# A change to a kernel

A Trainium2 kernel in Tile. Each change is traced through the code before it is run; then its result is given, and at the end why.

## The inputs

From the reference program:

~~~python
D_MODEL = 1024
BATCH = 1
SEQ = 256
DEPTH = 2
N_A_LAYERS = (DEPTH + 1) // 2
N_B_LAYERS = DEPTH - N_A_LAYERS
GDN_HEADS = 8
GDN_HEAD_DIM = 128
GDN_WIDTH = GDN_HEADS * GDN_HEAD_DIM
GDN_CONV = 4
GDN_CHUNK = 64
NSA_HEADS = 16
NSA_GROUPS = 4
NSA_HPG = NSA_HEADS // NSA_GROUPS
NSA_HEAD_DIM = 64
NSA_WIDTH = NSA_HEADS * NSA_HEAD_DIM
CMP_BLOCK = 32
CMP_STRIDE = 16
CMP_HIDDEN = 2 * NSA_HEAD_DIM
SEL_BLOCK = 64
TOP_N = 16
WINDOW = 512
Q_BLOCK = 128
N_BRANCHES = 3
N_KV_PARTS = 2 * N_BRANCHES
REL_BUCKETS = 32
REL_MAX_DIST = 128
MOE_GROUPS = 4
MOE_EXPERTS_PER_GROUP = 4
MOE_EXPERTS = MOE_GROUPS * MOE_EXPERTS_PER_GROUP
MOE_TOP_K = 2
MOE_HIDDEN = 256
DEEPNORM_ALPHA = (2 * DEPTH) ** 0.25
DEEPNORM_BETA = (8 * DEPTH) ** -0.25
LN_EPS = 1e-5
NORM_EPS = 1e-6
NEG_INF = -1e30
HEAD_DIM = 64
A_Q_HEADS = 8
A_KV_HEADS = 2
WINDOW_2 = 128
B_HEADS = 8
WIN_ROWS = 8
WIN_COLS = 16
QCOLS = 16
KCOLS = QCOLS + WIN_COLS
C_Q_HEADS = 8
C_KV_HEADS = 2
A_Q = A_Q_HEADS * HEAD_DIM
def setup_inputs(seed=0):
    out = dict(first_inputs(seed))
    for name, value in second_inputs(seed + 1).items():
        if name != "x":
            out[name + "_2"] = value
    return out
def setup_inputs(seed=0):
    import zlib
    import numpy as np
    out = dict(_drawn_inputs(seed))
    spreads = {}
    factors = {'gdn_norm_w': 8.0,
     'cmp_k_pos': 8.0,
     'cmp_v_pos': 3.503,
     'ln_mix_g': 2.679,
     'ln_ffn_g': 3.301,
     'moe_b_grp': 5.711,
     'moe_b_rt': 8.0,
     'ffn1_norm_2': 4.687,
     'mix_norm_2': 8.0,
     'sink_a_2': 8.0,
     'rpb_b_2': 4.922,
     'qnorm_c_2': 8.0,
     'knorm_c_2': 8.0,
     'ffn2_norm_2': 4.97,
     'final_norm_2': 2.734}
    for name, (base, spread) in spreads.items():
        noise = np.random.default_rng([zlib.crc32(name.encode()), seed]).standard_normal(out[name].shape)
        drawn = base * np.exp(spread * noise) if base else spread * noise
        out[name] = jnp.asarray(drawn.astype(out[name].dtype))
    for name, factor in factors.items():
        out[name] = (out[name] * factor).astype(out[name].dtype)
    return out
~~~

## The kernel

This version passes the check below. Parts that the changes do not touch are left out, as marked.

~~~python
import math
from contextlib import ExitStack
import numpy as np
import concourse.bass as bass
import concourse.tile as tile
from concourse import mybir
F32 = mybir.dt.float32
F32R = mybir.dt.float32r
I32 = mybir.dt.int32
AF = mybir.ActivationFunctionType
OP = mybir.AluOpType
AX = mybir.AxisListType
PSUM = bass.MemoryType.PSUM
D = 1024
KB = 8
T = 256
# ... lines 17 to 20 left out
CAP = 64
# ... lines 22 to 25 left out
_o = 48
for _e in range(1, 17):
    if _e < 16:
        MOE_GU[_e] = _o
        _o += 32
    if _e > 1:
        MOE_DN[_e - 1] = _o
        _o += 16
VEC = {}
for _i, _n in enumerate(["lmg0", "lmb0", "lfg0", "lfb0", "lmg1", "lmb1", "lfg1", "lfb1",
                         "f1n0", "mxn0", "f2n0", "f1n1", "mxn1", "f2n1", "fin"]):
    VEC[_n] = 8 * _i
NVEC = 120
class K:
    def __init__(s, nc, tc, I, ctx):
        s.nc, s.tc, s.I = nc, tc, I
        pool = lambda name, bufs, **k: ctx.enter_context(tc.tile_pool(name=name, bufs=bufs, **k))
        s.cp = pool("const", 1)
        s.ring = pool("ring", 4)
        s.hp = pool("hres", 1)
        s.xp = pool("xsplit", 1)
        s.sp = pool("small", 2)
        s.dp = pool("dram", 1, space=bass.MemoryType.DRAM)
        s.ps = pool("ps", 5, space=PSUM)
        s.pg = pool("pg", 3, space=PSUM)
        s.W = I["W"]
        s.chunk = 0
        s.raws = []
        s.groups = []
        s.stops = [2 * c for c in (MOE_AT[0], MOE_AT[0] + 48, MOE_AT[1], MOE_AT[1] + 48, I["W"].shape[0])]
        s.cur = None
        s.split_by = lambda g: "AV"
        s.ngroup = 0
        s.ahead = 2
        s.clock = 0
        s.queue = []
        s.pump = None
        s.ones = s.cp.tile([128, 128], F32, name="ones")
        nc.gpsimd.memset(s.ones, 1.0)
        s.mhalf = s.cp.tile([128, 3], F32, name="mhalf")
        nc.gpsimd.memset(s.mhalf, -0.5)
    def consts(s):
        s.ident = s.const("ident", [128, 128])
        s.vecs = s.const("vecs", [128, NVEC])
    def const(s, name, shape, pool=None, eng=None):
        t = (pool or s.cp).tile(shape, F32, name="c_" + name)
        (eng or s.nc.scalar).dma_start(t, s.I[name])
        return t
    def table(s, name):
        s.tc.keep_in_program_order(s.nc.scalar.preload_act_table_set(name))
    def bank(s, big=False):
        return (s.pg if big else s.ps).tile([128, 512], F32, name="bankg" if big else "bank")
    def later(s, n, fn):
        s.queue.append((s.clock + n, fn))
    def tick(s):
        s.clock += 1
        due = [q for q in s.queue if q[0] <= s.clock]
        s.queue = [q for q in s.queue if q[0] > s.clock]
        for _, fn in due:
            fn()
        if s.pump is not None:
            s.pump()
    def flush(s):
        while s.queue:
            s.clock += 1
            due = [q for q in s.queue if q[0] <= s.clock]
            s.queue = [q for q in s.queue if q[0] > s.clock]
            for _, fn in due:
                fn()
    @staticmethod
    def pipeline(units, lags):
        for n in range(len(units) + lags[-1]):
            for i, lag in enumerate(lags):
                if 0 <= n - lag < len(units):
                    units[n - lag][i]()
            yield
    def load(s):
        while len(s.raws) < RAW - 1 and s.chunk < 2 * s.W.shape[0]:
            c, half = divmod(s.chunk, 2)
            r = s.ring.tile([128, 1024], F32, name="wraw", bufs=RAW)
# ... lines 106 to 114 stand in the diff
            wl = s.ring.tile([128, 1024], F32R, name="wl")
            by = s.split_by(s.ngroup)
            s.ngroup += 1
            if by[0] == "A":
                nc.scalar.activation(wh, r, AF.Copy)
            else:
# ... lines 121 to 133 stand in the diff
            s.cur = [s.groups.pop(0), 0]
            s.fill()
        (wh, wl), b = s.cur
        assert b + n <= 8
        s.cur[1] = b + n
        sl = slice(b * 128, (b + n) * 128)
        return wh[:, sl], wl[:, sl]
    def mm3(s, out, w, x, start, stop, **k):
        (wh, wl), (xh, xl) = w, x
        mm = s.nc.tensor.matmul
        mm(out, wh, xh, start=start, stop=False, **k)
        mm(out, wh, xl, start=False, stop=False, **k)
        mm(out, wl, xh, start=False, stop=stop, **k)
    def tile1(s, kbs, x, N, tick=True, mid=False):
        ps = s.bank(True)
        for kb in range(kbs):
            s.mm3(ps[:, :N], s.nb(), x(kb), kb == 0, kb == kbs - 1)
            if mid and kb == kbs // 2 - 1:
                s.tick()
        if tick:
            s.tick()
        return ps[:, :N]
    def linear(s, mts, kbs, x, N):
        for mt in mts:
            yield mt, s.tile1(kbs, x, N)
    def rsqrt(s, x, n, mul, eps, out=None):
        v = s.nc.vector
        P = x.shape[0]
        a = s.sp.tile([128, n], F32, name="rs_a%d" % n)[:P]
        if n <= 3:
            y = s.sp.tile([128, n], F32, name="rs_y%d" % n)[:P]
            v.tensor_scalar(a, x, mul, eps, op0=OP.mult, op1=OP.add)
            s.nc.gpsimd.tensor_tensor(y, a, s.mhalf[:P, :n], op=OP.pow)
            return y
        t = s.sp.tile([128, n], F32, name="rs_t%d" % n)[:P]
        i = s.sp.tile([128, n], I32, name="rs_i%d" % n)[:P]
        y = out if out is not None else s.sp.tile([128, n], F32, name="rs_y%d" % n)[:P]
        v.tensor_scalar(a, x, mul, eps, op0=OP.mult, op1=OP.add)
        v.tensor_scalar(i, a.bitcast(I32), 1, None, op0=OP.arith_shift_right)
        v.tensor_scalar(y.bitcast(I32), i, -1.0, float(0x5f3759df), op0=OP.mult, op1=OP.add)
        for _ in range(3):
            v.tensor_mul(t, y, y)
            v.scalar_tensor_tensor(t, t, -0.5, a, op0=OP.mult, op1=OP.mult)
            v.scalar_tensor_tensor(y, t, 1.5, y, op0=OP.add, op1=OP.mult)
        return y
    def rows(s, out, col, w=128):
        s.nc.tensor.transpose(out, col.to_broadcast([w, 128]), s.ident[:w, :w])
    def split(s, x, h, l, eng=None):
        s.nc.scalar.activation(h, x, AF.Copy)
        s.nc.vector.tensor_sub(l, x, h.bitcast(F32))
    def vec(s, name, kb):
        return s.vecs[:, VEC[name] + kb:VEC[name] + kb + 1]
    def residual_norm(s, tiles_, h, g, b, alpha=ALPHA, meta=None):
        nc = s.nc
        V, A, G, PE = nc.vector, nc.scalar, nc.gpsimd, nc.tensor
        r = h[:, :, :T]
        two = lambda x: x.unsqueeze(1).to_broadcast([128, 2, T])
        pb, pv = s.bank(), s.bank()
        cm = s.np.tile([128, T], F32, name="ln_c", bufs=1)
        a1 = s.np.tile([128, 2, T], F32, name="ln_a1", bufs=1)
        a2 = s.np.tile([128, 2, T], F32, name="ln_a2", bufs=1)
        n = [0]
        def total(m):
            PE.matmul(pb[:, :T], s.ones, r[:, m], start=m == 0, stop=m == 3)
        def sums(x, i, last=False):
            for t in range(2):
                PE.matmul(pv[:, 2 * i + t:2 * i + t + 1], x[:, t * 128:(t + 1) * 128], s.ones[:, 0:1],
                          start=n[0] == 0, stop=last, skip_group_check=True)
                n[0] += 1
        def squares(k, w):
            sq = s.np.tile([128, 2, T], F32, name="ln_sq", tag="ln_sq")[:, :w]
            A.activation(sq, r[:, k:k + w], AF.Square)
            return sq
        def halfway():
            A.activation(cm, pb[:, :T], AF.Copy, scale=2.0 / D)
            for k in (4, 6):
                if alpha == 1.0:
                    (V if k == 4 else G).tensor_sub(r[:, k:k + 2], r[:, k:k + 2], two(cm))
                else:
                    V.scalar_tensor_tensor(r[:, k:k + 2], r[:, k:k + 2], alpha, two(cm), op0=OP.mult, op1=OP.subtract)
            for k in (0, 2):
                V.tensor_sub(r[:, k:k + 2], r[:, k:k + 2], two(cm))
# ... lines 216 to 221 stand in the diff
            ps = ps.rearrange("p (a b) -> p a b", a=w)
            if m < 4:
                V.scalar_tensor_tensor(rm, rm, alpha, ps, op0=OP.mult, op1=OP.add)
                for k in range(m, m + w):
                    s.later(1, lambda k=k: total(k))
                if m + w == 4:
                    s.flush()
                    halfway()
                continue
            V.tensor_add(rm, rm, ps)
            if m + w == 6:
                q = squares(4, 2)
                V.tensor_add(a1, a1, r[:, 4:6])
                V.tensor_add(a1[:, 0], a1[:, 0], a1[:, 1])
                G.tensor_add(a2, a2, q)
                V.tensor_add(a2[:, 0], a2[:, 0], a2[:, 1])
            elif m >= 6:
                q = squares(m, w)
                f1, f2 = r[:, m], q[:, 0]
                if w == 2:
                    f1 = a1[:, 1]
                    V.tensor_add(f1, r[:, 6], r[:, 7])
                    V.tensor_add(f2, f2, q[:, 1])
# ... lines 245 to 270 stand in the diff
        for k in range(0, KB, 2):
            y = s.np.tile([128, 2, T], F32, name="ln_y", tag="ln_sq")
            for sl in ([slice(0, 1), slice(1, 2)] if k == 0 else [slice(0, 2)]):
                w = sl.stop - sl.start
                row = lambda o: pr[:, o:o + T].unsqueeze(1).to_broadcast([128, w, T])
                V.tensor_mul(y[:, sl], r[:, k + sl.start:k + sl.stop], row(0))
                V.tensor_sub(y[:, sl], y[:, sl], row(T))
                for j in range(sl.start, sl.stop):
                    kb = k + j
                    gv, bv = s.vec(g, kb), s.vec(b, kb)
                    if meta is None:
                        A.activation(xh[:, kb, :T], y[:, j], AF.Identity, scale=gv, bias=bv)
                        A.activation(r[:, kb], y[:, j], AF.Identity, scale=gv, bias=bv)
                        V.tensor_sub(xl[:, kb, :T], r[:, kb], xh[:, kb, :T].bitcast(F32))
                    else:
                        (G if j else V).tensor_scalar(h[:, kb, 16:], y[:, j], gv, bv, op0=OP.mult, op1=OP.add)
                        A.copy(h[:, kb, :16], meta[:, kb])
        return h if meta is not None else (h, xh, xl)
    def gdn(s):
        nc, I, tc = s.nc, s.I, s.tc
        V, A, G, PE = nc.vector, nc.scalar, nc.gpsimd, nc.tensor
        f4 = lambda t: t.rearrange("p a b -> p (a b)")
        with ExitStack() as ctx:
            one = ctx.enter_context(tc.tile_pool(name="gdn", bufs=1))
            two = ctx.enter_context(tc.tile_pool(name="gdn2", bufs=2))
            s.table("natural_log_exp_and_others")
            h = s.hp.tile([128, KB, 272], F32, name="h")
            xh = s.xp.tile([128, KB, 272], F32R, name="xh", tag="xh")
            xl = s.xp.tile([128, KB, 272], F32R, name="xl", tag="xl")
            for k in range(0, KB, 2):
                A.dma_start(h[:, k:k + 2, :T], I["xT"][:, k:k + 2])
            s.fill()
            wab = s.const("w_ab", [128, KB, 16], one)
            rowsb = one.tile([128, 16], F32, name="gdn_rows")
            A.dma_start(rowsb, I["gdn_rows"].to_broadcast([128, 16]))
            gmask = s.const("gmask", [128, 4, 128], one)
            conv = s.const("conv", [128, 24, 4], one)
            gneg = s.const("gneg", [128, 128], one)
            gm1 = s.const("gm1", [128, 2, 128], one)
            bdm = s.const("bdm", [128, 8], one)
            normw = s.const("normw", [128, 1], one)
            s.consts()
            for k in range(0, KB, 2):
                s.split(h[:, k:k + 2, :T], xh[:, k:k + 2, :T], xl[:, k:k + 2, :T])
            X = lambda kb: (xh[:, kb, :T], xl[:, kb, :T])
            tile_ = lambda: s.tile1(KB, X, T, mid=True)
            at = lambda n, fn: s.later(n - s.clock, fn)
            c3 = lambda t: t.rearrange("p (t c) -> p t c", t=2)
            tl = lambda n: one.tile([128, 16], F32, name=n)
            ta, e, u, g, beta = tl("g_ta"), tl("g_e"), tl("g_u"), tl("g_g"), tl("g_beta")
            bc = lambda a: a.unsqueeze(1).to_broadcast([128, 2, 8])
            gc, ngc, kd, egc = tl("gc"), tl("ngc"), tl("kd"), tl("egc")
            dtot = one.tile([128, 2, 16], F32, name="dtot")
            E = one.tile([128, 8, 2, 128], F32, name="E", tag="E")
            def decay_in():
                ps = s.bank()
                for t in range(2):
                    for kb in range(KB):
                        PE.matmul(ps[:, t * 16:t * 16 + 16], h[:, kb, t * 128:(t + 1) * 128], wab[:, kb],
                                  start=kb == 0, stop=kb == KB - 1)
                pv = ps[:, :32].rearrange("p (t c) -> p t c", t=2)
                V.tensor_add(c3(ta), pv[:, :, 0:8], bc(rowsb[:, 0:8]))
                ab = tl("g_ab")
                A.activation(ab, ta, AF.Abs)
                A.activation(e, ab, AF.Exp, scale=-1.0)
                A.activation(c3(beta), pv[:, :, 8:16], AF.Exp, scale=-1.0)
                ea = one.tile([128, 8], F32, name="g_ea")
                A.activation(ea, rowsb[:, 8:16], AF.Exp)
                V.tensor_scalar(u, e, 1.0, None, op0=OP.add)
                lnu, d, ru = tl("g_lnu"), tl("g_d"), tl("g_ru")
                A.activation(lnu, u, AF.Ln)
                V.tensor_scalar(d, u, 1.0, None, op0=OP.subtract)
                V.tensor_sub(d, e, d)
                V.reciprocal(ru, u)
                V.tensor_mul(d, d, ru)
                V.tensor_add(lnu, lnu, d)
                V.scalar_tensor_tensor(lnu, ta, 0.0, lnu, op0=OP.max, op1=OP.add)
                V.scalar_tensor_tensor(c3(g), c3(lnu), -1.0, bc(ea), op0=OP.mult, op1=OP.mult)
                V.tensor_scalar(beta, beta, 1.0, None, op0=OP.add)
                V.reciprocal(beta, beta)
            def decays():
# ... lines 352 to 355 left out
                V.tensor_scalar(ngc, pc[:, 0:16], -1.0, None, op0=OP.mult)
# ... lines 357 to 360 left out
            def decay_rows(hh):
                pg = s.bank()
                for j in range(2):
                    for t in range(2):
                        c = t * 8 + hh + j
                        o = (j * 2 + t) * 128
                        s.rows(pg[:, o:o + 128], gc[:, c:c + 1])
                        V.scalar_tensor_tensor(E[:, hh + j, t], pg[:, o:o + 128], ngc[:, c:c + 1], gneg,
                                               op0=OP.add, op1=OP.add)
# ... lines 370 to 381 left out
            def conv_taps(m, ps, c=None):
                c = two.tile([128, T], F32, name="g_conv", bufs=3) if c is None else c
                A.activation(c, ps, AF.Identity, scale=conv[:, m, 3:4])
                for j in range(1, 4):
                    V.scalar_tensor_tensor(c[:, j:], ps[:, :T - j], conv[:, m, 3 - j:4 - j], c[:, j:],
                                           op0=OP.mult, op1=OP.add)
                return c
            silu = lambda out, x: tc.keep_in_program_order(A.activation(out, x, AF.Silu))
            def sumsq(x, dst, hd, when):
                sq = two.tile([128, T], F32, name="g_sq", bufs=3)
                G.tensor_mul(sq, x, x)
# ... lines 393 to 409 left out
            def key_a(hd):
                pb = s.bank()
                for t in range(2):
                    s.rows(pb[:, t * 128:(t + 1) * 128], rkb[:, t * 8 + hd:t * 8 + hd + 1])
                kbs[hd] = two.tile([128, T], F32, name="g_kb", bufs=3)
                V.tensor_mul(kbs[hd], fm[:, hd], pb[:, :T])
            def key_b(hd):
# ... lines 417 to 422 left out
                for t in range(2):
                    c = t * 8 + hd
                    sl = slice(t * 128, (t + 1) * 128)
                    V.scalar_tensor_tensor(kkT[:, hd, t], pk[:, sl], rk[:, c:c + 1], E[:, hd, t],
                                           op0=OP.mult, op1=OP.mult)
# ... lines 428 to 435 left out
            G.memset(Ti, 0.0)
            G.memset(f4(Ti)[:, 0:256:17], 1.0)
            def invert():
# ... lines 439 to 444 left out
                with tc.high_priority(offset=400):
# ... lines 446 to 458 left out
                    for q in range(4):
                        for dst, src, eng in ((Tbd, Tc, V), (Xbd, Xc, G if q % 2 else V)):
# ... lines 461 to 465 left out
            q4 = lambda: two.tile([128, 4, 128], F32, name="g_q4", bufs=10)
            def merge_m(q, lv):
                um = q4()
                G.tensor_mul(um, kk16[:, q * 4:q * 4 + 4], gm1[:, lv].unsqueeze(1).to_broadcast([128, 4, 128]))
# ... lines 470 to 497 left out
            def query_scale():
                s.rsqrt(pssq[:, :16], 16, 1.0, 1e-6, out=rq)
                V.tensor_scalar(rq, rq, 128.0 ** -0.5, None, op0=OP.mult)
            def query_a(hd):
                pb = s.bank()
                for t in range(2):
                    s.rows(pb[:, t * 128:(t + 1) * 128], rq[:, t * 8 + hd:t * 8 + hd + 1])
                    s.rows(pb[:, 256 + t * 128:384 + t * 128], egc[:, t * 8 + hd:t * 8 + hd + 1])
                qn = fm[:, 8 + hd]
                V.tensor_mul(qn, qn, pb[:, :T])
                qe = kbs[hd] = two.tile([128, T], F32, name="g_kb", bufs=3)
                V.tensor_mul(qe, qn, pb[:, T:])
            def query_b(hd):
                pb = s.bank()
                for t in range(2):
# ... lines 513 to 515 left out
                    V.scalar_tensor_tensor(qkT[:, hd, t], pb[:, sl], rk[:, c:c + 1], E[:, hd, t],
                                           op0=OP.mult, op1=OP.mult)
# ... lines 518 to 529 left out
            def scan_v(gr, n):
                t, c = divmod(n, 2)
                pr = slice(c * 64, c * 64 + 64)
# ... lines 533 to 539 left out
                if n:
                    for i in range(4):
                        PE.matmul(pvn[gr][pr, i * 128:(i + 1) * 128], nwT[:, gr * 4 + i, t, pr], St[gr, n][:, i],
                                  start=False, stop=True, skip_group_check=True)
                V.tensor_copy(f4(vn[gr, t][pr]), pvn[gr][pr, :])
            def scan_s(gr, n):
                t, c = divmod(n - 1, 2)
                pr = slice(c * 64, c * 64 + 64)
                pS = s.bank()
                St[gr, n] = q4()
                for i in range(4):
                    PE.matmul(pS[:, i * 128:(i + 1) * 128], kdec[pr, gr * 4 + i, t], vn[gr, t][pr, i], start=True, stop=True)
                if n == 1:
                    V.tensor_copy(f4(St[gr, n]), pS)
                else:
                    for i in range(4):
                        c_ = t * 8 + gr * 4 + i
                        V.scalar_tensor_tensor(St[gr, n][:, i], St[gr, n - 1][:, i], dtot[:, c, c_:c_ + 1],
                                               pS[:, i * 128:(i + 1) * 128], op0=OP.mult, op1=OP.add)
# ... lines 559 to 581 left out
            def out_a(hd):
                pb = s.bank()
                for t in range(2):
                    c_ = t * 4 + hd % 4
                    s.rows(pb[:, t * 128:(t + 1) * 128], ro[hd // 4][:, c_:c_ + 1])
                V.scalar_tensor_tensor(oT[:, hd], oT[:, hd], normw, pb[:, :T], op0=OP.mult, op1=OP.mult)
            def out_b(hd):
                G.tensor_mul(oT[:, hd], oT[:, hd], sz[:, hd])
# ... lines 590 to 646 left out
            s.flush()
            return s.residual_norm(s.linear(range(8), KB, lambda kb: (oh[:, kb, :T], ol[:, kb, :T]), T), h,
                                   "lmg0", "lmb0")
    def moe(s, layer, h, xh, xl):
        nc, I, tc = s.nc, s.I, s.tc
        V, A, G, PE = nc.vector, nc.scalar, nc.gpsimd, nc.tensor
        f2 = lambda t: t.rearrange("p a b -> p (a b)")
        first = MOE_AT[layer]
        meta = s.const("metaT", [128, KB, 16]) if layer == 1 else None
        with ExitStack() as ctx:
            one = ctx.enter_context(tc.tile_pool(name="moe%d" % layer, bufs=1))
            two = ctx.enter_context(tc.tile_pool(name="moe2%d" % layer, bufs=2))
# ... lines 659 to 690 left out
            def route():
# ... lines 692 to 702 left out
                V.scalar_tensor_tensor(p2_, o1, -2.0, p, op0=OP.mult, op1=OP.add)
# ... lines 704 to 723 left out
            def places():
# ... lines 725 to 730 left out
                pv = pp[:, 0:32].rearrange("p (t e) -> p t e", t=2)
                V.scalar_tensor_tensor(posm, pv, 1.0, mask, op0=OP.add, op1=OP.mult)
                V.tensor_scalar(posm, posm, -1.0, None, op0=OP.add)
# ... lines 734 to 741 left out
                V.scalar_tensor_tensor(gover, posm, float(CAP), gate, op0=OP.is_ge, op1=OP.mult)
# ... lines 743 to 748 left out
            def slot_gates_out():
                pv = pgc[:CAP, 2:32].rearrange("p (e b) -> p e b", b=2)
                for b in range(2):
                    V.reduce_sum(gcol[b * CAP:(b + 1) * CAP, 1:16], pv, axis=AX.X)
            XT = one.tile([128, 2, 2, D], F32R, name="m_xt", tag="m_xt")
# ... lines 754 to 760 left out
            def gather(q, kb):
# ... lines 762 to 765 left out
                for part in range(2):
                    for t in range(2):
                        PE.matmul(pg[:, part * w:(part + 1) * w], XT[:, t, part, kb * 128:(kb + 1) * 128],
                                  f2(OH[:, t, 3 * q + 1:3 * q + 4]), start=t == 0, stop=t == 1)
# ... lines 770 to 797 left out
            def gate_rows(gate_, e):
                pgt = s.bank()
                for t in range(2):
                    s.rows(pgt[:, t * 128:(t + 1) * 128], gate_[:, t, e:e + 1])
                return pgt[:, :T].unsqueeze(1).to_broadcast([128, 2, T])
            def dense_hidden(pg, pu, gr=None):
                sg = one.tile([128, 2, T], F32, name="m_sg")
                hh = two.tile([128, 2, T], F32R, name="m_hh", bufs=1)
                hl = two.tile([128, 2, T], F32R, name="m_hl", bufs=1)
                A.activation(f2(sg), pg, AF.Silu)
                if gr is not None:
                    V.tensor_mul(sg, sg, gr)
                V.tensor_mul(f2(sg), f2(sg), pu)
# ... lines 811 to 830 left out
            for m in range(0, 8, 2):
                y = two.tile([128, 2, T], F32, name="m_y0", tag="m_gu")
                V.tensor_mul(y, py0[m // 2].rearrange("p (a b) -> p a b", a=2), gr)
                V.scalar_tensor_tensor(h[:, m:m + 2, :T], h[:, m:m + 2, :T], ALPHA, y, op0=OP.mult, op1=OP.add)
# ... lines 835 to 853 left out
            def selector(e):
                pb = s.bank()
                for t in range(2):
                    s.rows(pb[:, t * 128:(t + 1) * 128], posm[:, t, e:e + 1])
                Sel[e] = two.tile([128, T], F32R, name="m_sel", bufs=8)
                V.tensor_scalar(Sel[e], pb[:, :T], slotp, None, op0=OP.is_equal)
            def hidden(e):
# ... lines 861 to 865 left out
                A.activation(f2(sg), pt[:, :2 * CAP], AF.Silu)
                V.tensor_mul(f2(sg), f2(sg), pt[:, 2 * CAP:4 * CAP])
                s.split(sg, hd[:, :, :CAP], hd[:, :, CAP:])
                HDs[e] = hd
            def down(e):
# ... lines 871 to 878 left out
                for b in range(2):
                    yh = two.tile([128, 512], F32R, name="m_yh%d" % b, bufs=4 + b)
                    yl = two.tile([128, 512], F32R, name="m_yl%d" % b, bufs=4 + b)
                    A.activation(yh, py[b], AF.Copy, scale=gc)
                    V.scalar_tensor_tensor(yl, py[b], gc, yh.bitcast(F32), op0=OP.mult, op1=OP.subtract)
# ... lines 884 to 956 left out
            def last():
# ... lines 958 to 961 left out
            return s.residual_norm(last(), h, "lfg%d" % layer,
                                   "lfb%d" % layer, 1.0, meta)
    def nsa(s, h, xh, xl):
        nc, I = s.nc, s.I
        V, A, G, PE = nc.vector, nc.scalar, nc.gpsimd, nc.tensor
        X = lambda kb: (xh[:, kb, :T], xl[:, kb, :T])
        with ExitStack() as ctx:
            one = ctx.enter_context(s.tc.tile_pool(name="nsa", bufs=1))
            two = ctx.enter_context(s.tc.tile_pool(name="nsa2", bufs=2))
# ... lines 971 to 973 left out
            G.tensor_add(TB[:, :, 0], TB[:, :, 0], caus.unsqueeze(1).to_broadcast([128, 16, 128]))
# ... lines 975 to 977 left out
            for c in range(2):
                G.tensor_add(cb[:, c], cb[:, c], cmask[:, c].unsqueeze(1).to_broadcast([128, 16, 16]))
# ... lines 980 to 988 left out
            for j in range(2):
                G.memset(KP[j][:, 4], 0.0)
# ... lines 991 to 1005 left out
            def hidden(j):
# ... lines 1007 to 1014 left out
                G.memset(hd, 0.0)
                A.activation(hd[:, :, 0:15], pcv[:, 0:4], AF.Silu, bias=hb)
                hid[j] = hd
            def compressed():
# ... lines 1019 to 1023 left out
                for gp in range(2):
                    hr = one.tile([128, 4, 32], F32, name="n_hr%d" % gp)
                    V.tensor_copy(hr, hid[1][:, 2 * gp:2 * gp + 2].rearrange("p a b -> p (a b)").unsqueeze(1).to_broadcast([128, 4, 32]))
                    pv = s.bank()
                    PE.matmul(pv[:, :64], hr.rearrange("p a b -> p (a b)"), w2[:, 1], start=True, stop=True)
                    V.tensor_mul(VB[:, gp], pv[:, :64].unsqueeze(1).to_broadcast([128, 8, 64]),
                                 bdm.unsqueeze(2).to_broadcast([128, 8, 64]))
            sg = one.tile([128, 2, 16, 3], F32, name="n_sg")
            def gates():
# ... lines 1033 to 1039 left out
                V.tensor_scalar(sgf, sgf, 1.0, None, op0=OP.add)
# ... lines 1041 to 1054 left out
            def cmp_softmax(gp):
                pcs = [s.bank() for _ in range(2)]
                for c in range(2):
                    for half in range(2):
                        for j in range(4):
                            pr = slice(half * 64, half * 64 + 64)
                            o = (c * 4 + j) * 16
                            PE.matmul(pcs[half][:, o:o + 16], Q[pr, 4 * gp + j, c * 128:(c + 1) * 128], KC[pr, gp],
# ... lines 1063 to 1078 left out
                V.tensor_scalar(sm[:, 0], sm[:, 0], rv, None, op0=OP.mult)
# ... lines 1080 to 1087 left out
            def unit(j, c):
# ... lines 1089 to 1091 left out
                def scores():
                    P = st["P"] = two.tile([128, 2, 2, 256], F32, name="n_p", bufs=4)
                    mx = two.tile([128, 2, 2], F32, name="n_mx")
                    sm = two.tile([128, 2, 2], F32, name="n_sm")
                    for half in range(2):
                        pr = slice(half * 64, half * 64 + 64)
                        pq = s.bank()
                        rhs = KA[pr, gp] if c else KA[pr, gp, :, 1]
                        PE.matmul(pq[:, :2 * nk], Q[pr, j, c * 128:(c + 1) * 128],
                                  rhs.rearrange("p a b c -> p (a b c)") if c else rhs, start=True, stop=True)
                        tb = TB[:, 2 * j + half].rearrange("p a b -> p (a b)")[:, :nk]
                        for br in range(2):
                            V.tensor_tensor_reduce(P[:, half, br, :nk], pq[:, br * nk:(br + 1) * nk], tb, 1.0, -3e38,
                                                   op0=OP.add, op1=OP.max, accum_out=mx[:, half, br:br + 1])
                        V.tensor_scalar(mx[:, half], mx[:, half], -1.0, None, op0=OP.mult)
# ... lines 1107 to 1111 left out
                    for half in range(2):
                        for br in range(2):
                            p = P[:, half, br, :nk]
                            (G if half and br else V).tensor_scalar(p, p, sm[:, half, br:br + 1], None, op0=OP.mult)
                def turn():
                    P = st["P"]
                    for half in range(2):
# ... lines 1119 to 1123 left out
                        PT = st[half] = two.tile([128, 512], F32, name="n_pt", bufs=4)
                        (A.copy if half else V.tensor_copy)(PT[:, :2 * nk], pt[:, :2 * nk])
                def values():
                    if c == 0:
                        po[j] = s.bank()
                    for half in range(2):
                        pr = slice(half * 64, half * 64 + 64)
                        o = po[j][pr, c * 128:(c + 1) * 128]
# ... lines 1132 to 1166 left out
    def open_second(s, ctx):
        nc, I = s.nc, s.I
        s.p2 = ctx.enter_context(s.tc.tile_pool(name="second", bufs=1))
# ... lines 1170 to 1188 left out
    def rms_tile(s, st, h, kb, g, adder=None):
# ... lines 1190 to 1199 left out
        else:
            sq = s.p2.tile([128, L], F32, name="sq", bufs=4)
# ... lines 1202 to 1205 left out
        else:
            xh, xl = st["xh"], st["xl"]
            nc.scalar.activation(xh[:, kb], h[:, kb], AF.Copy, scale=gv)
            nc.vector.scalar_tensor_tensor(xl[:, kb], h[:, kb], gv, xh[:, kb].bitcast(F32), op0=OP.mult,
# ... lines 1210 to 1215 left out
    def rms_rows(s, st):
        rs = s.rsqrt(st["ss"][:, :3], 3, 1.0 / D, 1e-6)
        pb = s.bank()
        for b, o in enumerate((0, 128, 144)):
            s.rows(pb[:, o:o + 128], rs[:, b:b + 1])
        rb = s.p2.tile([128, L], F32, name="rb", bufs=2)
        s.nc.vector.tensor_copy(rb, pb[:, :L])
        return rb
    def ffn(s, l, k, st, h, nxt):
        nc, I = s.nc, s.I
        V, A, G = nc.vector, nc.scalar, nc.gpsimd
        with ExitStack() as ctx:
            one = ctx.enter_context(s.tc.tile_pool(name="ffn%d%d" % (l, k), bufs=1))
            two = ctx.enter_context(s.tc.tile_pool(name="ffn2%d%d" % (l, k), bufs=3))
# ... lines 1230 to 1234 left out
            for j in range(22):
# ... lines 1236 to 1243 left out
                G.tensor_mul(g, g, u)
                s.split(g, hh[:, j], hl[:, j])
            st = {}
            for m, ps in s.linear(range(8), 22, lambda kb: (hh[:, kb], hl[:, kb]), L):
                V.scalar_tensor_tensor(h[:, m], ps, 0.5, h[:, m], op0=OP.mult, op1=OP.add)
                s.rms_tile(st, h, m, nxt)
        return st
    def mixer(s, l, st, h, bt, nxt):
        nc, I = s.nc, s.I
        V, A, G, PE = nc.vector, nc.scalar, nc.gpsimd, nc.tensor
        with ExitStack() as ctx:
            one = ctx.enter_context(s.tc.tile_pool(name="mx%d" % l, bufs=1))
            two = ctx.enter_context(s.tc.tile_pool(name="mx2%d" % l, bufs=2))
# ... lines 1257 to 1260 left out
            f2 = lambda t: t.rearrange("p a b -> p (a b)")
            NP = 6
            Pb = [one.tile([128, LP], F32, name="x_p%d" % i) for i in range(NP)]
            for p in Pb:
                G.memset(p[:, L:], 0.0)
            pn = [0]
            gain = one.tile([128, 4, L], F32, name="x_gain")
            for i in range(4):
                V.tensor_scalar(gain[:, i], s.ropeC[:, i % 2], s.qkn[:, l, i:i + 1], None, op0=OP.mult)
# ... lines 1270 to 1278 left out
            O = [two.tile([128, 2, 4, L], F32R, name="x_o", bufs=3) for _ in range(3)]
            def to_tokens(ps, dst):
                v = two.tile([128, LP], F32, name="x_v")
                G.memset(v[:, L:], 0.0)
# ... lines 1283 to 1289 left out
            def rope(ps, out, rot, cos, sin, sc=None, sq=None):
                x = two.tile([128, L], F32, name="x_x")
                if sc is None:
                    V.tensor_mul(x, ps, rb)
                else:
                    V.scalar_tensor_tensor(x, ps, sc, rb, op0=OP.mult, op1=OP.mult)
                if sq is not None:
                    G.tensor_mul(sq, x, x)
                def go():
                    pr = s.bank()
                    PE.matmul(pr[:, :L], s.rot[:, rot], x, start=True, stop=True)
                    y = two.tile([128, L], F32, name="x_y")
                    V.tensor_mul(y, pr[:, :L], sin)
                    G.tensor_mul(x, x, cos)
                    G.tensor_add(out, x, y)
                s.later(1, go)
            rqs = {}
            def key_norm(sqk, kraw):
# ... lines 1308 to 1311 left out
                def go():
# ... lines 1313 to 1318 left out
                    V.scalar_tensor_tensor(KC, kraw, 0.125, pb[:, :L], op0=OP.mult, op1=OP.mult)
# ... lines 1320 to 1331 left out
            def soft(rows_, nk, mask, sink, rq):
# ... lines 1333 to 1336 left out
                for i, pq in enumerate(rows_):
# ... lines 1338 to 1340 left out
                    if mask is not None:
                        V.tensor_tensor_reduce(p[:, :nk], pq[:, :nk], mask(i), 1.0, -3e38, op0=OP.add, op1=OP.max,
# ... lines 1343 to 1345 left out
                if sink is not None:
                    V.tensor_tensor(mx, mx, sink, op=OP.max)
                if rq is not None:
                    V.scalar_tensor_tensor(mx, mx, -1.0, rq, op0=OP.mult, op1=OP.mult)
                else:
                    V.tensor_scalar(mx, mx, -1.0, None, op0=OP.mult)
                for i, (p, pq) in enumerate(zip(ps_, rows_)):
                    A.activation(p[:, :nk], p[:, :nk] if mask is not None else pq[:, :nk], AF.Exp,
                                 bias=mx[:, i:i + 1], scale=rq[:, i:i + 1] if rq is not None else 1.0,
                                 accum_out=sm[:, i:i + 1])
                if sink is not None:
# ... lines 1357 to 1360 left out
                for i, p in enumerate(ps_):
                    V.tensor_scalar(p[:, :nk], p[:, :nk], sm[:, i:i + 1], None, op0=OP.mult)
                return ps_
            def turned(p, nk, evac):
                pt = s.bank()
                if nk == L:
                    for b in range(3):
                        PE.transpose(pt[:96, b * 128:(b + 1) * 128], p[:, b * 96:(b + 1) * 96], s.ident)
                    PT = two.tile([96, 3, 128], F32, name="x_pt", bufs=4)
                    evac(f2(PT), pt[:96, :384])
                else:
                    PE.transpose(pt[:16, :128], p[:, :16], s.ident)
                    PT = two.tile([16, 1, 128], F32, name="x_pt16")
                    evac(f2(PT), pt[:16, :128])
                return PT
            po = {}
            def attend(br, q, k, v):
                oh, ol = O[br][:, 0], O[br][:, 1]
                def scores(pq, out, j, hf, tok, nk, **kw):
                    pr = slice(hf * 64, hf * 64 + 64)
                    PE.matmul(pq[out, :nk], q(j)[pr, tok], k(j)[pr, :nk], start=True, stop=True, **kw)
# ... lines 1382 to 1440 left out
            pv = lin()
            rb = s.rms_rows(st)
            rope(pk, KA, 0, s.ropeA[:, 0], s.ropeA[:, 1], sc=0.125)
            to_tokens(pv, VA)
            for j in range(4):
                rope(lin(), QA[:, j], 0, s.ropeA[:, 0], s.ropeA[:, 1])
            for j in range(4):
                V.scalar_tensor_tensor(QKB[:, 1, j], lin(), 0.125, rb, op0=OP.mult, op1=OP.mult)
# ... lines 1449 to 1461 left out
            for br in range(3):
                ob = lambda kb: (O[br][:, 0, kb], O[br][:, 1, kb])
                for m in range(8):
                    t = two.tile([128, L], F32, name="x_t", bufs=2)
# ... lines 1466 to 1468 left out
                    if br == 0:
                        V.scalar_tensor_tensor(merged[:, m], t, 1.0, pu, op0=OP.add, op1=OP.mult)
                    else:
                        V.scalar_tensor_tensor(t, t, 1.0, pu, op0=OP.add, op1=OP.mult)
                        G.tensor_add(merged[:, m], merged[:, m], t)
                    if br == 2:
                        if ml is None:
                            ml = two.tile([128, 2, 4, L], F32R, name="x_ml", tag="x_o", bufs=3).rearrange("p a b t -> p (a b) t")
# ... lines 1477 to 1480 left out
            for m, ps in s.linear(range(8), KB, lambda kb: (mh[:, kb], ml[:, kb]), L):
                V.scalar_tensor_tensor(h[:, m], ps, 0.5, h[:, m], op0=OP.mult, op1=OP.add)
                s.rms_tile(st, h, m, nxt)
        return st
    def second(s, h, out):
        st = {}
# ... lines 1487 to 1493 left out
        s.flush()
# ... lines 1495 to 1541 left out
    same = t[:, None] // 64 == t[None] // 64
# ... lines 1543 to 1638 left out
    st = np.clip(c - 8, 0, 48)
# ... lines 1640 to 1654 left out
def program(nc, tc, I, out):
    with ExitStack() as ctx:
        k = K(nc, tc, I, ctx)
        with tc.tile_pool(name="norm", bufs=2) as k.np:
# ... lines 1659 to 1664 left out
def kernel(**inputs):
# ... lines 1666 to 1675 left out
    return np.ascontiguousarray(o.transpose(2, 1, 0).reshape(1, T, D))
~~~

## The check

Each version is built for the chip and then run in the instruction-level simulator with its race detector on. The run must end, and the outputs must be finite and agree with the reference within bounds. A version can fail by a data race, a semaphore race, a deadlock, NaN or inf, wrong values, a read of memory that it has not written, or a refusal by the build. The simulator fills memory that was never written with NaN and refuses most reads of bytes that still belong to an earlier tile. Tile gives a tile its slot at its first write; tiles of one tag take their slots in the order in which the code first writes them, while other ready work may be reordered; a deadlock over slots is found when the kernel is built. The race detector takes semaphore waits and drains, with what follows from them, as order. Queue order serves between TensorE's matmuls and transposes, except in the row-tile case below; on another engine it does not order a compute instruction's write after an earlier compute instruction's read, whatever the distance. It also counts as data races, when nothing orders them, two engines on one PSUM bank and 32-partition quadrant, reads included; two matmuls from different row tiles of one tiling mode into one bank and quadrant; and two Pool instructions in which different Q7 cores both read or both write the same 16 partitions, the cores being counted from each operand's start partition. A wait on an engine's compute instruction covers its earlier compute instructions. Most reads of SBUF or PSUM bytes last written under another tensor's name are refused, padding included.

## Change 1, to the kernel above

~~~diff
--- before.py
+++ after.py
@@ -106,9 +106,10 @@
             s.nc.sync.dma_start(r, s.W[c][:, half * 1024:(half + 1) * 1024])
             s.chunk += 1
             s.raws.append(r)
-    def fill(s):
+    def fill(s, load=True):
         nc = s.nc
-        s.load()
+        if load:
+            s.load()
         while len(s.groups) < s.ahead and s.ngroup < s.stops[0]:
             r = s.raws.pop(0)
             wh = s.ring.tile([128, 1024], F32R, name="wh")
@@ -121,13 +122,8 @@
                 (nc.gpsimd if by[0] == "P" else nc.vector).tensor_copy(wh, r)
             (nc.gpsimd if by[1] == "P" else nc.vector).tensor_sub(wl, r, wh.bitcast(F32))
             s.groups.append((wh, wl))
-            s.load()
-    def go_on(s, ins=None):
-        s.stops.pop(0)
-        if ins is None:
-            return s.fill()
-        with s.tc.issue_after(ins.ins):
-            s.fill()
+            if load:
+                s.load()
     def nb(s, n=1):
         if s.cur is None or s.cur[1] == 8:
             s.fill()
@@ -216,6 +212,24 @@
             q0, q1 = squares(0, 2), squares(2, 2)
             V.tensor_add(a1, r[:, 0:2], r[:, 2:4])
             G.tensor_add(a2, q0, q1)
+        def stats():
+            s.flush()
+            s.stops.pop(0)
+            s.fill(False)
+            st = s.np.tile([128, 4, 2], F32, name="ln_st", bufs=1)
+            mu, nv, va, mr = (st[:, i] for i in range(4))
+            V.tensor_scalar(mu, pv[:, 0:2], 1.0 / D, None, op0=OP.mult)
+            V.scalar_tensor_tensor(nv, mu, -1.0, mu, op0=OP.mult, op1=OP.mult)
+            V.tensor_scalar(nv, nv, 1e-5, None, op0=OP.add)
+            V.scalar_tensor_tensor(va, pv[:, 2:4], 1.0 / D, nv, op0=OP.mult, op1=OP.add)
+            rs = s.np.tile([128, 2], F32, name="ln_rs", bufs=1)
+            G.tensor_tensor(rs, va, s.mhalf[:, :2], op=OP.pow)
+            V.tensor_mul(mr, mu, rs)
+            pr = s.bank()
+            for t in range(2):
+                s.rows(pr[:, t * 128:(t + 1) * 128], rs[:, t:t + 1])
+                s.rows(pr[:, T + t * 128:T + (t + 1) * 128], mr[:, t:t + 1])
+            return pr
         for m, ps in tiles_:
             w = ps.shape[1] // T
             rm = r[:, m:m + w]
@@ -245,26 +259,12 @@
                 last = m + w == 8
                 if last:
                     V.tensor_add(a1[:, 0], a1[:, 0], f1)
-                    end = V.tensor_add(a2[:, 0], a2[:, 0], f2)
+                    V.tensor_add(a2[:, 0], a2[:, 0], f2)
                     f1, f2 = a1[:, 0], a2[:, 0]
                 s.later(1, lambda f1=f1: sums(f1, 0, last))
                 s.later(1, lambda f2=f2: sums(f2, 1, last))
-                if last:
-                    s.go_on(end)
-        s.flush()
-        st = s.np.tile([128, 4, 2], F32, name="ln_st", bufs=1)
-        mu, nv, va, mr = (st[:, i] for i in range(4))
-        V.tensor_scalar(mu, pv[:, 0:2], 1.0 / D, None, op0=OP.mult)
-        V.scalar_tensor_tensor(nv, mu, -1.0, mu, op0=OP.mult, op1=OP.mult)
-        V.tensor_scalar(nv, nv, 1e-5, None, op0=OP.add)
-        V.scalar_tensor_tensor(va, pv[:, 2:4], 1.0 / D, nv, op0=OP.mult, op1=OP.add)
-        rs = s.np.tile([128, 2], F32, name="ln_rs", bufs=1)
-        G.tensor_tensor(rs, va, s.mhalf[:, :2], op=OP.pow)
-        V.tensor_mul(mr, mu, rs)
-        pr = s.bank()
-        for t in range(2):
-            s.rows(pr[:, t * 128:(t + 1) * 128], rs[:, t:t + 1])
-            s.rows(pr[:, T + t * 128:T + (t + 1) * 128], mr[:, t:t + 1])
+        with s.tc.block():
+            pr = stats()
         if meta is None:
             xh = s.xp.tile([128, KB, 272], F32R, name="xh", tag="xh")
             xl = s.xp.tile([128, KB, 272], F32R, name="xl", tag="xl")
~~~

### Trace

1. The diff, hunk by hunk.
 a. `fill` takes `load=True`; both calls to `s.load()` become conditional. This touches tag `wraw` (RAW slots), `wh`/`wl` (4 slots each) and the lists `raws` and `groups`.
 b. `go_on` is deleted, with its `issue_after` edge.
 c. A local `stats()` holds flush, `stops.pop(0)`, `fill(False)`, the `ln_st`/`ln_rs` arithmetic, the pow, and four `rows` transposes into a bank `pr`.
 d. The `end = ...` binding and the `go_on(end)` call go; the straight-line code is replaced by `with s.tc.block(): pr = stats()`.

2. Hunk a: can `raws.pop(0)` meet an empty list? Before the block, `load` tops `raws` up to RAW - 1 at each `fill()`, while `chunk < 2 * W.shape[0]`. A later `fill()` at a stop pops nothing, because `ngroup < stops[0]` is false, yet still loads. At the first boundary ngroup is 2 * MOE_AT[0], so `raws` holds RAW - 1 entries. `fill(False)` pops at most `ahead - len(groups)`, which is 2 with `ahead = 2`. RAW and any later change of `ahead` are in omitted lines. The fourth call has the whole second-stage weight stream ahead of it, so chunks are not short there either. Nothing printed shows the pop failing.

3. Does the skipped load lose a chunk? `s.chunk` moves only in `load`, and `raws` keeps chunk order. After the block `raws` is shorter by 2. The next `nb` finds `cur[1] == 8`, calls `fill()`, and that calls `load()`, which resumes at the same `s.chunk`. `ngroup` and the chunk sequence stay paired, so each `wh`/`wl` still carries its own 1024 columns. Only prefetch time changes.

4. Hunk b: are the stops popped the same number of times? `stops` has 5 entries. `residual_norm` runs after gdn, moe 0, nsa and moe 1: 4 pops, leaving `2 * W.shape[0]`. Before, the pop came once per call when `m + w == 8`; now it comes once per call after the loop. A printed caller of `go_on` outside `residual_norm` does not exist, and a fifth caller would have emptied the list before a final `stops[0]`. The sizes agree: `_o` starts at 48, adds 15 * 48 = 720, total 768 blocks, or 48 chunks of 16 blocks, the `MOE_AT + 48` constant.

5. Is some `nb()` called between the old place of the pop and the new one? For `s.linear(range(8), ...)` the yield for mt = 7 is the last, and its 64 blocks (8 groups) are already taken; resuming the generator ends it. For `last()` the tail is omitted, but the MoE weights end at the 768th block as well. A `nb()` after the last yield would have no printed cause.

6. Removal of `issue_after(end.ins)`: did anything depend on that edge? It held the weight splits behind the `a2` addition on its own engine, for scheduling. The splits write new `wh`/`wl` tiles and read `r`; they share no bytes with `a2`. RAW on `wraw` and WAR on the ring slots follow from tile accesses, so no data order is lost.

7. Closure values: the lambdas read `last` late. With w = 1, the m = 6 pair is queued and run by `tick` inside tile 7, before the body sets `last` for m = 7, so stop=False. The m = 7 pair runs in `flush` with last=True. With w = 2, there is one pair with last=True. `stats()` does not rebind `last`, `n` or `f1`, so the `pv` start flag remains only on n[0] == 0. The `pv` columns are 2*i + t = 0..3, each written before `mu` reads 0:2 and `va` reads 2:4.

8. Slots in the block. Could a `wh` writer wait on a reader placed after it? At the boundary `groups` is empty and the whole of `cur` has been used by matmuls ahead of the block. Two new groups against 4 slots need only earlier matmuls. `wraw` input tiles were filled by DMAs issued ahead of the block, each into a slot whose split also came ahead: RAW slots against RAW - 1 held tiles. No DMA inside the block needs a slot, since loading is off.

9. PSUM: `pr` takes one of the 5 `ps` slots. `pb` was last read by `cm` in `halfway`, and `pv` is live until `va`. Other `bank` tiles are written and read by code ahead of the block, so their release cannot need an instruction after it. `pr` is read by `V.tensor_mul(y, ..., row(0))` after the block; its release therefore falls after the block, and nothing inside asks for another bank after `pr`.

10. Bufs=1 tiles: `ln_st` and `ln_rs` from one call must be free before the next call's block. Their readers are the small vector ops, pow and the transposes, all inside the earlier block. No cycle. The names are unchanged and all columns used are written: mu, nv, va, mr, each [128, 2].

11. Legality: the pow is on Pool with `va` and `mhalf`, both SBUF. Pool has no PSUM operand, as the Trainium skill's "PSUM — Partial Sum Buffer" requires. `pr` is written by TensorE in four 128-column ranges of one 2 KiB bank, all transposes by one queue and full row span. VectorE reads only later, under tile tracking.

12. Does the block itself remove a wait? What `tc.block()` emits is not printed; the Trainium skill does not say. A conditional's contents form a scheduling unit not interleaved with outside work. With that reading, every input to the unit (a1, a2, `wraw`, released `wh`/`wl`) comes from code before it, and every output (`pr`, two groups) is consumed after it. No cycle forms between unit and surroundings, and dependencies by access history cross its edge.

13. Weighing: the riskiest new access is the split of `raws` inside a unit, into `wh`/`wl` slots. It closes through `if load: s.load()` staying off inside and all previous readers being earlier in the code. The remaining doubt is the unseen behaviour of `block()` and omitted RAW and any later change of `ahead`. The forecast is a pass with slightly altered timing.

Verdict before the run: it passes the check (chance of passing: 80 in 100).

### Result

The version passed the check.

## Why change 1 passed

A near version deadlocked:

~~~text
DeadlockException: Deadlock detected!
Tile wraw_2587 (needed by I-2578, BassTileConditionalBlock from kernel.py::269) is waiting for a slot of tag 'wraw' (without tag= or offset=, a tile's tag is its name) of pool 'ring' (bufs=6); only 5 of that tag's slots are held (by wraw_2340, wraw_2373, wraw_2406, wraw_2451, wraw_2483), but this control-flow block can't start until as many are free as its body uses.
If the tiles on a line above must be live at the same time, raise bufs= for their tag or give some of them another tag.
  line 1675, in kernel: with tile.TileContext(nc) as tc:
~~~

From that version to this one:

~~~diff
--- before.py
+++ after.py
@@ -107,7 +107,8 @@
             s.chunk += 1
             s.raws.append(r)
-    def fill(s):
+    def fill(s, load=True):
         nc = s.nc
-        s.load()
+        if load:
+            s.load()
         while len(s.groups) < s.ahead and s.ngroup < s.stops[0]:
             r = s.raws.pop(0)
@@ -122,11 +123,6 @@
             (nc.gpsimd if by[1] == "P" else nc.vector).tensor_sub(wl, r, wh.bitcast(F32))
             s.groups.append((wh, wl))
-            s.load()
-    def go_on(s, ins=None):
-        s.stops.pop(0)
-        if ins is None:
-            return s.fill()
-        with s.tc.issue_after(ins.ins):
-            s.fill()
+            if load:
+                s.load()
     def nb(s, n=1):
         if s.cur is None or s.cur[1] == 8:
@@ -219,5 +215,6 @@
         def stats():
             s.flush()
-            s.go_on()
+            s.stops.pop(0)
+            s.fill(False)
             st = s.np.tile([128, 4, 2], F32, name="ln_st", bufs=1)
             mu, nv, va, mr = (st[:, i] for i in range(4))
~~~

The risky place is the weight prefetch inside `with s.tc.block()`. The near version's message gives `wraw` 6 slots, so `len(s.raws) < RAW - 1` keeps 5 raw tiles held. Their first readers are the splits in `fill`, and the next two of those splits sit inside the block. There, `s.go_on()` called the loading `fill()`: after each `raws.pop(0)` and split, `s.load()` started another `wraw` DMA in the same block.

With `ahead = 2` as printed and no groups left at the boundary, that is two new tiles against one free slot. The deciding rule comes from the message: the block "can't start until as many are free as its body uses". The held tiles named in it are released only by splits in or after the block, so the block waited on itself.

In this version `s.fill(False)` still pops and splits two raw tiles, but both `if load:` guards are false, so the body first-writes no `wraw` tile. It needs no free slot of that tag, and it reads tiles loaded earlier. `s.chunk` moves only in `load`, so no chunk is lost: the next `nb` calls `fill()` outside the block and resumes there. The two `wh`/`wl` pairs take slots freed by matmuls ahead of the block.

On a chip. No chip run of this version is shown, and a pass in the simulator leaves that open.

The trace in hindsight. The forecast was right. Step 8 decided it: "No DMA inside the block needs a slot, since loading is off", set beside `RAW` slots against `RAW - 1` held tiles. Step 3 closed the skipped load by following `s.chunk`. Step 12 rested on a guess about what `tc.block()` emits, and steps 2, 4 and 5 touched left-out lines (`RAW`, any later change of `ahead`, the tail of `last()`). The pass settles for the build that these leave no deadlock, and the message supplies `RAW` as 6 and the slot rule that the trace did not have. The trace also did not ask what a loading `fill()` would have cost in the block.

To carry over. When code moves into a scheduling block while, as here, tiles of a tag that the block does not use stay held through it, count for that tag the tiles first written inside the block against the slots free before it starts; slots released only by readers inside the block do not count.
